# A change to a kernel

A Trainium2 kernel in raw Bass. Each change is traced through the code before it is run; then its result is given, and at the end why.

## The inputs

From the reference program:

~~~python
D_MODEL = 1024
BATCH = 1
SEQ = 256
DEPTH = 4
DEC_BATCH = 8
DEC_SEQ = 1
PAST_LEN = 256
PAGE_SIZE = 128
N_MIXERS = 3
N_LAYERS_A = (DEPTH + 2) // 3
N_LAYERS_B = (DEPTH + 1) // 3
N_LAYERS_C = DEPTH // 3
EPS = 1e-6
A_CHUNK = 128
A_HALF = 3 * D_MODEL
A_GROUPS = 8
A_GROUP_DIM = A_HALF // A_GROUPS
GLA_HEADS = 4
GLA_DK = D_MODEL // 2 // GLA_HEADS
GLA_DV = D_MODEL // GLA_HEADS
GLA_GATE_RANK = 16
GLA_GATE_NORM = 16.0
GLA_CHUNK = 64
GLA_PROJ = 2 * GLA_HEADS * GLA_DK + 2 * GLA_HEADS * GLA_DV + GLA_GATE_RANK
MOBA_HEADS = 16
MOBA_DH = D_MODEL // MOBA_HEADS
MOBA_BLOCK = 256
MOBA_TOPK = 3
MOBA_QBLK = 8
REL_BUCKETS = 32
REL_MAX_DIST = 128
D_FF = -(-8 * D_MODEL // (3 * 256)) * 256
kernel_name = "interleaved_sgu_gla_moba_decoder_step"
~~~

The reference program's inputs, by name, type and shape:

~~~text
x_prompt: float32 [1, 256, 1024]
x_sample: float32 [8, 1, 1024]
cache_k: float32 [1, 20, 128, 16, 64]
cache_v: float32 [1, 20, 128, 16, 64]
page_table: int32 [8, 2]
state_gla: float32 [1, 8, 4, 128, 256]
norm_mix: float32 [4, 1024]
norm_ffn: float32 [4, 1024]
norm_final: float32 [1024]
w_in_a: float32 [2, 1024, 6144]
ln_a_g: float32 [2, 3072]
ln_a_b: float32 [2, 3072]
w_s_a: float32 [2, 8, 128, 128]
b_s_a: float32 [2, 8, 128]
w_out_a: float32 [2, 3072, 1024]
w_in_b: float32 [1, 1024, 3088]
w_gate_b: float32 [1, 16, 512]
b_gate_b: float32 [1, 512]
gn_b: float32 [1, 256]
w_out_b: float32 [1, 1024, 1024]
w_in_c: float32 [1, 1024, 3072]
w_out_c: float32 [1, 1024, 1024]
rel_bias: float32 [32, 16]
w_up: float32 [4, 1024, 5632]
w_down: float32 [4, 2816, 1024]
~~~

## The kernel

This version passes the check below. Parts that the changes do not touch are left out, as marked.

~~~python
from contextlib import ExitStack
import concourse.bass as bass
from concourse import mybir
import numpy as np
F32 = mybir.dt.float32
F32R = mybir.dt.float32r
I32 = mybir.dt.int32
ALU = mybir.AluOpType
ACT = mybir.ActivationFunctionType
AX = mybir.AxisListType
P = 128
D = 1024
DC = D // P
SEQ = 256
NSAMP = 8
TOK = SEQ + NSAMP
NBLK = SEQ // P
DEPTH = 4
EPS = 1e-6
HALF = 3 * D
# ... lines 21 to 29 left out
NPAGES = 2
NPOOL = NSAMP * NPAGES * 5 // 4
BUCKETS = 32
MAXDIST = 128
STRIP = 3 * P - 1
NEG = -1e30
DFF = 2816
FC = DFF // P
KC = 8
PW = 256
SLOTS = 2
# ... lines 41 to 47 stand in the diff
def run_loop(eng, start, end, body, peel=False):
    if peel:
        body(start, True)
        start += 1
    if end - start == 1:
        body(start, False)
    elif start < end:
        with eng.Fori(start, end) as i:
            body(i, False)
# ... lines 57 to 60 left out
def chunk(tensor, m):
    return tensor[:, one(m), :].rearrange("p a t -> p (a t)")
class Steps:
    def __init__(self, sem, names):
        self.sem, self.names, self.at = sem, names, 0
# ... lines 66 to 73 left out
def make_plan():
    now = dict(piece=0, tile=0, norm=0, func=0, turn=0, act=0)
    phases = {}
    def add(name, **count):
# ... lines 78 to 80 left out
    add("load", tile=DC, norm=1)
    for layer in range(DEPTH):
        if layer % 3 == 0:
            add(("in", layer), piece=2 * HC // 2, tile=2 * HC, func=2 * HC, turn=HC)
            add(("mix", layer), act=HC)
            add(("out", layer), piece=4 * HC // KC, tile=DC, norm=1)
        else:
            turns = 2 * DC // 2 if layer % 3 == 1 else 3 * DC
            add(("in", layer), piece=3 * DC // 2, tile=3 * DC, func=turns, turn=turns)
            add(("mix", layer), act=DC)
            add(("out", layer), piece=DC // 2, tile=DC, norm=1)
        add(("up", layer), piece=FC, tile=2 * FC, func=FC, act=FC)
        add(("down", layer), piece=12, tile=DC, norm=int(layer < DEPTH - 1))
    add("final", tile=DC)
    return phases
def build(nc, A):
    ph = make_plan()
    with ExitStack() as ctx:
        def sem(name):
            return ctx.enter_context(nc.semaphore(name))
        allps = ctx.enter_context(nc.psum_tensor("banks", [P, 8, 512], F32))
        ps = [allps[:, b, :] for b in range(8)]
        SS = ps[4]
        TURN = [ps[5], ps[6]]
        start_of, top = {}, [16640]
        def sb(name, shape, dt=F32):
            size = int(np.prod(shape[1:])) * 4
            start_of[name] = top[0]
            top[0] += -(-size // 32) * 32
            return nc.alloc_sbuf_tensor_at(name, shape, dt, offset=start_of[name])
        def over(name, host, offset, shape, dt=F32):
            start_of[name] = start_of[host] + offset
            return nc.alloc_sbuf_tensor_at(name, shape, dt, offset=start_of[host] + offset)
        raw = sb("raw", [P, SLOTS, KC, PW])
        whi = sb("whi", [P, SLOTS, KC, PW], F32R)
        wlo = sb("wlo", [P, SLOTS, KC, PW], F32R)
        x = sb("x", [P, DC, TOK])
        xh = sb("xh", [P, DC, TOK], F32R)
        xl = sb("xl", [P, DC, TOK], F32R)
        xg = sb("xg", [P, 2, TOK])
        tbuf = sb("tbuf", [P, BANKS, TOK])
        gbuf = sb("gbuf", [P, BANKS, TOK])
        gs = sb("gs", [P, 2, TOK])
        abuf = sb("abuf", [P, 2, TOK])
# ... lines 125 to 131 stand in the diff
        own = sb("own", [P, NSAMP])
        head_of = sb("head_of", [P, MH])
        cols = sb("cols", [P, 70])
        w_rank = sb("w_rank", [P, DC, RANK])
        w_gate = sb("w_gate", [RANK, GH * DK])
        table = sb("table", [1, NSAMP * NPAGES], I32)
        lncols = sb("lncols", [P, 4 * HC])
        stats = sb("stats", [P, NBLK, 6, 6])
        moments = sb("moments", [P, NBLK, 2])
        lnstd = sb("lnstd", [P, NBLK])
        lninv = sb("lninv", [P, NBLK])
        lnshift = sb("lnshift", [P, NBLK])
        small = sb("small", [P, 16])
        eps = sb("eps", [P, 1])
        softs = sb("softs", [P, 2, 3, NBLK, 2])
        acth = sb("acth", [P, HC, TOK], F32R)
        actl = sb("actl", [P, HC, TOK], F32R)
        feat = sb("feat", [P, HC, TOK])
        vt = sb("vt", [P, NBLK, HALF])
        vts = sb("vts", [NSAMP, HALF])
        assert top[0] <= 229344, top[0]
        TAIL = DC * TOK * 4
        xin = over("xin", "vt", 0, [P, NBLK + 1, D])
        col_rows = over("col_rows", "vt", 4 * 3 * D, [70, P])
# ... lines 156 to 162 stand in the diff
        ws_bias = over("ws_bias", "acth", 8192, [P, GROUPS, P])
        ln_shift = over("ln_shift", "actl", HC * (TOK - P) * 4, [P, HC, P])
        ws_t = over("ws_t", "gs", 0, [P, GROUPS, P])
        vs = over("vs", "vts", 0, [P, NSAMP, HC])
        vs_mid = over("vs_mid", "vts", 768, [P, NSAMP, HC])
        vs_sq = over("vs_sq", "vts", 1536, [P, NSAMP, HC])
        vs_out = over("vs_out", "vts", 2304, [P, NSAMP, HC])
# ... lines 170 to 185 left out
        loga = over("loga", "acth", TAIL, [P, GH, TOK])
        zt = over("zt", "acth", TAIL + 4224, [P, GH, TOK])
        decay = [over("decay0", "acth", TAIL + 4224, [P, GH, SEQ]),
                 over("decay1", "acth", TAIL + 8448, [P, GH, SEQ])]
        level_mask = over("level_mask", "gs", 0, [P, len(LEVELS), P], I32)
        rank_hi = over("rank_hi", "acth", TAIL + 12544, [P, DC, RANK], F32R)
        rank_lo = over("rank_lo", "acth", TAIL + 13056, [P, DC, RANK], F32R)
        gl = over("gl", "acth", TAIL + 13568, [RANK, TOK])
        ea = over("ea", "acth", TAIL + 14624, [P, GH, NSAMP])
        states = over("states", "actl", TAIL, [P, NSAMP // 2, GH, DV])
        v_row = over("v_row", "tbuf", 0, [P, 2, D])
        v_scratch = nc.dram_tensor("sample_values", [NSAMP, D], F32)
# ... lines 198 to 203 left out
        head_std = over("head_std", "acth", TAIL, [P, GH, TOK])
        s_fin = over("s_fin", "acth", TAIL + 4224, [P, GH, DV])
        strip = over("strip", "acth", TAIL, [P, MH, 2 * P])
        pages = over("pages", "actl", TAIL, [P, PAGE_SLOTS, D])
        q_row = over("q_row", "acth", 0, [P, 2, D])
        prod = over("prod", "actl", 0, [P, 2, D])
        relb = over("relb", "gs", 0, [BUCKETS, NSAMP, MH])
# ... lines 211 to 217 stand in the diff
        sbias = over("sbias", "xl", 7200, [P, SEQ + 1])
        ext = over("ext", "xh", 0, [P, D])
        new_qk = over("new_qk", "xh", 4096, [P, DC, NSAMP])
        new_z = over("new_z", "xh", 4352, [P, NSAMP, DC, 2])
        new_own = over("new_own", "xh", 4864, [P, NSAMP])
        new_p = over("new_p", "xh", 4896, [NSAMP, P])
        sp_tok = over("sp_tok", "xh", 5408, [P, NPAGES, NSAMP, 2 * MH])
        scratch = nc.dram_tensor("bias_by_distance", [MH, STRIP + 1], F32)
        q_scratch = nc.dram_tensor("sample_queries", [NSAMP, D], F32)
        raw_landed = [sem(f"raw_landed{s}") for s in range(SLOTS)]
        w_hi = sem("w_hi")
        w_lo = sem("w_lo")
        mm_done = sem("mm_done")
        tile_made = sem("tile_made")
        bank_read = sem("bank_read")
        gained = sem("gained")
# ... lines 234 to 240 stand in the diff
        func_done = sem("func_done")
        turned = sem("turned")
        unturned = sem("unturned")
        gs_done = sem("gs_done")
        a_done = sem("a_done")
        ah_done = sem("ah_done")
        al_done = sem("al_done")
# ... lines 248 to 278 left out
        stored = sem("stored")
# ... lines 280 to 292 left out
        fin_landed = sem("fin_landed")
        STORES = []
        def store(eng, out, src):
            eng.dma_start(out, src).then_inc(stored, 16)
# ... lines 297 to 315 left out
        def stream(sp, name):
            pieces, step, n = pieces_of(name)
            base, per = ph[name]["piece"], len(pieces)
            def body(i, shift, between=None):
                for t, (w, c, k, col) in enumerate(pieces):
                    need(sp, w_lo, 2 * per * i + 2 * (base + t - SLOTS + 1))
                    at = i * step + (col + shift)
                    columns = slice(at, at + PW) if isinstance(at, int) else bass.ds(at, PW)
                    sp.dma_start(raw[:, t % SLOTS, 0:k, :], w[:, c:c + k, columns])\
                        .then_inc(raw_landed[t % SLOTS], 16)
                    if between is not None:
                        sp_keys(sp, between + per * i + t)
            if name[0] == "out" and name[1] % 3:
                body(0, 0, ph[name]["piece"] - ph[("in", 2)]["piece"] if name[1] == 2 else None)
                (sp_states if name[1] == 1 else sp_pages)(sp)
                body(1, 0)
            elif name == ("in", 2):
                for i in range(n):
                    body(i, 0, 0)
            elif name[0] == "in" and name[1] % 3 == 0:
                run_loop(sp, 0, n // 2, lambda i, f: body(i, HALF), peel=base == 0)
                run_loop(sp, n // 2, n, lambda i, f: body(i, -HALF))
            else:
                run_loop(sp, 0, n, lambda i, f: body(i, 0))
        def split_hi(act, landed, used, slot, half, k):
            act.wait_ge(raw_landed[slot], landed)
            need(act, mm_done, used)
# ... lines 343 to 351 left out
        def split_next(eng, name, i, t, half, last=False):
            pieces, base = pieces_of(name)[0], ph[name]["piece"]
# ... lines 354 to 357 left out
            at = base + t
# ... lines 359 to 364 left out
        def tile_mms(pe, bank, slot, half, chunks, rh, rl, c0, depth):
            side = slice(half * P, half * P + P)
            for c in chunks:
                pe.matmul(bank[:, 0:TOK], whi[:, slot, c, side], rh[:, c0 + c, :],
                          start=(c0 + c == 0), stop=False)
                pe.matmul(bank[:, 0:TOK], whi[:, slot, c, side], rl[:, c0 + c, :],
                          start=False, stop=False)
                mm = pe.matmul(bank[:, 0:TOK], wlo[:, slot, c, side], rh[:, c0 + c, :],
# ... lines 373 to 389 stand in the diff
            out = TURN[j % 2]
            for b in range(NBLK):
                pe.transpose(out[:, b * P:(b + 1) * P], gbuf[:, j, b * P:(b + 1) * P], ident[:, :])
            pe.transpose(out[0:NSAMP, SEQ:SEQ + P], gbuf[:, j, SEQ:TOK], ident[:, :])\
                .then_inc(turned, 1)
        def pe_project(pe, name, start, end, turns_from=None, new_norm=None):
            at = ph[name]
# ... lines 397 to 402 left out
            def body(i, first):
                for t in range(2):
                    for half in range(2):
                        pe.wait_ge(w_lo, 4 * i + (2 * (p0 + t) + half + 1))
                        j = 2 * t + half
                        need(pe, bank_read, t0 + 4 * i + j - BANKS + 1)
                        if first and new_norm is not None and j == 0:
                            for c in range(DC):
                                pe.wait_ge(xl_done, DC * new_norm + c + 1)
                                mm = tile_mms(pe, ps[j], t, half, [c], xh, xl, 0, DC)
                        else:
                            mm = tile_mms(pe, ps[j], t, half, range(KC), xh, xl, 0, DC)
                        mm.then_inc(mm_done, 1)
                        if first and new_norm is not None and j == 0:
                            sum_squares(pe, new_norm)
                        if turns_from is not None and not (first and j == 0):
                            turn(i, j - 1)
            run_loop(pe, start, end, body, peel=turns_from is not None or new_norm is not None)
            if turns_from is not None:
                turn(end - 1, BANKS - 1)
        def pe_out(pe, name):
            at = ph[name]
# ... lines 425 to 427 left out
            acts = ph[("mix", name[1])] if name[0] == "out" else ph[("up", name[1])]
            def body(i, first):
                for t, (_, c0, k, _) in enumerate(pieces):
                    panel = t // (per // 2)
                    for half in range(2):
                        pe.wait_ge(w_lo, 2 * per * i + (2 * (at["piece"] + t) + half + 1))
                        j = 2 * panel + half
                        if c0 == 0:
                            need(pe, bank_read, at["tile"] + 4 * i + j - BANKS + 1)
                        if first and panel == 0 and half == 0:
                            for c in range(k):
                                pe.wait_ge(al_done, acts["act"] + c0 + c + 1)
                                mm = tile_mms(pe, ps[j], t % SLOTS, half, [c], acth, actl, c0, depth)
                        else:
                            mm = tile_mms(pe, ps[j], t % SLOTS, half, range(k), acth, actl, c0, depth)
                        mm.then_inc(mm_done, 1)
            run_loop(pe, 0, steps, body, peel=True)
        def mm_value(name, i, j):
            pieces = pieces_of(name)[0]
            per, p0 = len(pieces), ph[name]["piece"]
            each = per // 2
            return 2 * per * i + (2 * p0 + 2 * each * (j // 2) + 2 * (each - 1) + j % 2 + 1)
        def new_chunk_vector(dve, norm, gain, m, j, tile, tile_wait, add):
            dve.wait_ge(*tile_wait)
            if add:
                dve.tensor_tensor(chunk(x, m), chunk(x, m), ps[j % BANKS][:, 0:TOK],
                                  ALU.add).then_inc(bank_read, 1)
            else:
                dve.tensor_copy(chunk(x, m), ps[j % BANKS][:, 0:TOK]).then_inc(bank_read, 1)
            if norm is None:
                return
            need(dve, xl_done, DC * norm + m - 1)
            dve.wait_ge(bank_read, tile + 1)
            dve.tensor_scalar(xg[:, j % 2, :], chunk(x, m),
                              cols[:, one(m + gain)], None, ALU.mult).then_inc(gained, 1)
        def new_chunk_lo(dve, norm, m, j):
            dve.wait_ge(xh_done, DC * norm + m + 1)
            dve.tensor_tensor(chunk(xl, m), xg[:, j % 2, :],
                              chunk(xh, m).bitcast(F32), ALU.subtract).then_inc(xl_done, 1)
        def new_chunk_scalar(act, norm, m, j):
            act.wait_ge(gained, DC * norm + m + 1)
            act.activation(chunk(xh, m), xg[:, j % 2, :], ACT.Copy)\
                .then_inc(xh_done, 1)
        def gain_of(name):
# ... lines 472 to 474 left out
            return DC * (DEPTH + layer) if kind == "out" else DC * (layer + 1)
        def has_norm(name):
            return name != ("down", DEPTH - 1)
        def vector_out(dve, name):
            at = ph[name]
            per = len(pieces_of(name)[0])
            norm = at["norm"] if has_norm(name) else None
            def body(i, last):
                for t in range(per):
                    for half in range(2):
                        whole = t % (per // 2) == per // 2 - 1
                        j = 2 * (t // (per // 2)) + half
                        if whole:
                            new_chunk_vector(dve, norm, gain_of(name), 4 * i + j, j,
                                             at["tile"] + 4 * i + j,
                                             (mm_done, mm_value(name, i, j)), True)
                        if half == 0:
                            split_next(dve, name, i, t, half, last)
                        if whole and norm is not None:
                            new_chunk_lo(dve, norm, 4 * i + j, j)
                        if half == 1:
                            split_next(dve, name, i, t, half, last)
            if norm is None:
                body(0, False)
                body(1, True)
            else:
                run_loop(dve, 0, 2, lambda i, f: body(i, False))
        def scalar_out(act, name):
            at = ph[name]
            per = len(pieces_of(name)[0])
            def body(i, last):
                for t in range(per):
                    for half in range(2):
                        if half == 0:
                            split_next(act, name, i, t, half, last)
# ... lines 510 to 515 stand in the diff
                body(0, False)
# ... lines 517 to 537 stand in the diff
            act.activation(rms[:, :], SS[:, 0:TOK], ACT.Sqrt, scale=1.0 / D, bias=eps[:, :])\
                .then_inc(rms_done, 1)
        def vector_rinv(dve, norm):
            dve.wait_ge(rms_done, norm + 1)
            dve.reciprocal(rinv[:, :], rms[:, :]).then_inc(rinv_done, 1)
            dve.wait_ge(rinv_done, norm + 1)
        def vector_up(dve, layer):
            name = ("up", layer)
            at = ph[name]
            f0, a0, g0 = at["func"], at["act"], FC * layer
            def act_lo(i, j):
                dve.wait_ge(ah_done, a0 + 2 * i + j + 1)
                dve.tensor_tensor(chunk(actl, 2 * i + j), abuf[:, j, :],
                                  chunk(acth, 2 * i + j).bitcast(F32), ALU.subtract)\
                    .then_inc(al_done, 1)
            def body(i, first):
                if first:
                    vector_rinv(dve, at["norm"] - 1)
                for j in range(2):
                    need(dve, func_done, f0 + 2 * i + j - 1)
                    dve.wait_ge(mm_done, mm_value(name, i, j))
                    dve.tensor_tensor(tbuf[:, j, :], ps[j][:, 0:TOK], rinv[:, :], ALU.mult)\
                        .then_inc(bank_read, 1)
                    split_next(dve, name, i, 0, j)
                for j in range(2):
                    dve.wait_ge(func_done, f0 + 2 * i + j + 1)
                    dve.tensor_tensor(gs[:, j, :], gbuf[:, j, :], rinv[:, :], ALU.mult)\
                        .then_inc(gs_done, 1)
                for j in range(2):
                    dve.wait_ge(gs_done, g0 + 2 * i + j + 1)
                    dve.wait_ge(mm_done, mm_value(name, i, 2 + j))
                    need(dve, al_done, a0 + 2 * i + j - 1)
                    dve.tensor_tensor(abuf[:, j, :], ps[2 + j][:, 0:TOK], gs[:, j, :], ALU.mult)\
                        .then_inc(bank_read, 1)
                    if j == 1:
                        act_lo(i, 0)
                    split_next(dve, name, i, 1, j)
                act_lo(i, 1)
            run_loop(dve, 0, FC // 2, body, peel=True)
        def scalar_up(act, layer):
            name = ("up", layer)
            at = ph[name]
            t0, a0, g0 = at["tile"], at["act"], FC * layer
# ... lines 581 to 586 stand in the diff
                    if not first:
                        act.wait_ge(gs_done, g0 + 2 * i + j - 1)
                    act.activation(gbuf[:, j, :], tbuf[:, j, :], ACT.Silu).then_inc(func_done, 1)
                for j in range(2):
                    split_next(act, name, i, 1, j)
                    act.wait_ge(bank_read, t0 + 4 * i + 2 + j + 1)
                    act.activation(chunk(acth, 2 * i + j), abuf[:, j, :], ACT.Copy)\
                        .then_inc(ah_done, 1)
            run_loop(act, 0, FC // 2, body, peel=True)
# ... lines 596 to 617 left out
        def pe_load(pe):
# ... lines 619 to 622 left out
            for m in range(DC):
                need(pe, bank_read, m - BANKS + 1)
# ... lines 625 to 632 left out
        def vector_load(dve):
            dve.memset(eps[:, :], EPS).then_inc(ones_done, 1)
            dve.memset(ones[:, :], 1.0).then_inc(ones_done, 1)
# ... lines 636 to 649 left out
        def scalar_load(act):
            for half in range(2):
                split_hi(act, 16, 0, 0, half, KC)
            for m in range(DC):
                new_chunk_scalar(act, 0, m, m)
                act.activation(x_sq[:, m, :], x[:, m, :], ACT.Square).then_inc(x_sq_done, 1)
            for half in range(2):
                split_hi(act, 16, 0, 1, half, KC)
        def vector_in(dve, name, start, end, whole=False, sum_keys=False, first_of_phase=False):
            at = ph[name]
            def body(i, first):
                for t in range(2):
                    if first and first_of_phase and t == 0:
                        vector_rinv(dve, at["norm"] - 1)
                    for j in (2 * t, 2 * t + 1):
                        dve.wait_ge(mm_done, mm_value(name, i, j))
                        out = chunk(feat, 4 * i + j) if whole else tbuf[:, j, :]
                        if not whole:
                            need(dve, func_done, at["func"] + 4 * i + j - BANKS + 1)
                        dve.tensor_tensor(out, ps[j][:, 0:TOK], rinv[:, :], ALU.mult)\
                            .then_inc(bank_read, 1)
                        split_next(dve, name, i, t, j % 2)
                        if sum_keys:
                            at_b = MH * NPAGES * (i + (-start)) + MH * (j // 2)
                            vector_sum_keys(dve, SUMS * (i + (-start)) + j, j % 2,
                                            bass.ds(at_b, MH), j % NPAGES)
            run_loop(dve, start, end, body, peel=first_of_phase)
        def scalar_in(act, name, start, end, func, turns=False, first_of_phase=False):
            at = ph[name]
# ... lines 679 to 694 left out
            def body(i, first):
                for t in range(2):
                    if first and first_of_phase and t == 0:
                        scalar_rms(act, at["norm"] - 1)
                    for j in (2 * t, 2 * t + 1):
                        split_next(act, name, i, t, j % 2)
                        if func is None:
                            continue
                        act.wait_ge(bank_read, at["tile"] + 4 * i + j + 1)
                        need(act, turned, 4 * (i + (-start)) + (at["turn"] + j - BANKS + 1))
                        act.activation(gbuf[:, j, :], chunk(feat, 4 * i + j), func)\
                            .then_inc(func_done, 1)
                        if turns and not (first and j == 0):
                            finish_turn(i, j - 1)
            if turns:
                need(act, stored, 16 * (0, 0, 1)[name[1]])
            run_loop(act, start, end, body, peel=turns or first_of_phase)
# ... lines 712 to 717 left out
        SGU_VECTOR = ["first_w", "first_b", "sum", "mid", "sq", "var", "inv", "hat", "gain", "out",
# ... lines 719 to 734 left out
        def pool_sgu(pool, layer):
            s = sgu_number(layer)
            at = ph[("in", layer)]
# ... lines 738 to 743 left out
            pool.affine_select(out=ws_nat[:, :, :], in_=ws_nat[:, :, :], compare_op=ALU.is_ge,
                               fill=0.0, base=0, pattern=[[0, GROUPS], [-1, P]],
# ... lines 746 to 751 left out
        def pe_sgu(pe, layer, new_norm):
            s = sgu_number(layer)
            at = ph[("in", layer)]
            vs_all = vs[:, :, :].rearrange("p b c -> p (b c)")
            W_BANKS = [ps[7], ps[4]]
            def turn(m):
                pe.wait_ge(func_done, at["func"] + m + 1)
                need(pe, unturned, 2 * (at["turn"] + m - 1))
# ... lines 760 to 764 left out
            def mix(c):
                g = c // GC
                pe.wait_ge(ln_scaled, 2 * LN_STEPS * s + 2 * (c * P // LN_COLS) + 2)
                need(pe, mix_read, HC * s + c - 1)
# ... lines 769 to 772 left out
            for i in range(2 * HC):
                slot, half, j = i // 2 % SLOTS, i % 2, i % BANKS
                pe.wait_ge(w_lo, 2 * at["piece"] + i + 1)
                need(pe, bank_read, at["tile"] + i - BANKS + 1)
# ... lines 777 to 797 left out
                if i == 12:
                    pe.wait_ge(ws_ready, 2 * (s + 1))
                    for h in range(2):
                        pe.matmul(W_BANKS[h][:, :], ones[:, 0:P],
                                  ws_t[:, 4 * h:4 * h + 4, :].rearrange("p g t -> p (g t)"),
                                  start=True, stop=True).then_inc(rows_summed, 1)
                if i == HC:
                    pe.wait_ge(row_sum_done, 2 * (s + 1))
                    pe.wait_ge(vs_done, HC * (s + 1))
                    sgu_t.did(pe.matmul(ps[7][:, 0:NSAMP * HC], ones[:, 0:P], vs_all, start=True,
                                        stop=True, skip_group_check=True), ("sum", s))
                if i == HC + 2:
                    sgu_v.wait(pe, ("sq", s))
                    sgu_t.did(pe.matmul(ps[7][:, NSAMP * HC:2 * NSAMP * HC], ones[:, 0:P],
# ... lines 812 to 822 left out
        def vector_sgu(dve, layer):
            s = sgu_number(layer)
            at, acts = ph[("in", layer)], ph[("mix", layer)]
# ... lines 826 to 836 left out
            def sample_step(n):
                if n == 0:
                    wt(dve, ("sum", s))
                    did(dve.tensor_reduce(vs_sum[:, :], ps[7][:, 0:NSAMP * HC]
                                          .rearrange("p (b c) -> p b c", b=NSAMP), AX.X, ALU.add),
                        ("sum", s))
                    wv(dve, ("sum", s))
                    did(dve.scalar_tensor_tensor(out=vs_mid[:, :, :], in0=per_sample(vs_sum),
                                                 scalar=-1.0 / HALF, in1=vs[:, :, :], op0=ALU.mult,
                                                 op1=ALU.add), ("mid", s))
                if n == 1:
                    wv(dve, ("mid", s))
                    did(dve.tensor_tensor(vs_sq[:, :, :], vs_mid[:, :, :], vs_mid[:, :, :], ALU.mult),
                        ("sq", s))
                if n == 2:
                    wt(dve, ("var", s))
                    did(dve.tensor_reduce(vs_var[:, :], ps[7][:, NSAMP * HC:2 * NSAMP * HC]
                                          .rearrange("p (b c) -> p b c", b=NSAMP), AX.X, ALU.add),
                        ("var", s))
                if n == 3:
# ... lines 857 to 859 left out
                    did(dve.tensor_tensor(vs_out[:, :, :], vs_mid[:, :, :], per_sample(vs_inv),
                                          ALU.mult), ("hat", s))
                    wv(dve, ("hat", s))
                    did(dve.tensor_tensor(vs_out[:, :, :], vs_out[:, :, :],
                                          per_chunk(lncols[:, gain0:gain0 + HC]), ALU.mult),
                        ("gain", s))
                    wv(dve, ("gain", s))
                    did(dve.tensor_tensor(vs_out[:, :, :], vs_out[:, :, :],
                                          per_chunk(lncols[:, bias0:bias0 + HC]), ALU.add),
                        ("out", s))
                if n == 4:
                    wv(dve, ("out", s))
                    did(dve.tensor_tensor(vs_mix[:, :, :], vs_out[:, :, :],
                                          per_chunk(first_w[:, :, :].rearrange("p g k -> p (g k)")),
                                          ALU.mult), ("scaled", s))
                    wv(dve, ("scaled", s))
                    did(dve.tensor_tensor(vs_mix[:, :, :], vs_mix[:, :, :],
                                          per_chunk(first_b[:, :, :].rearrange("p g k -> p (g k)")),
                                          ALU.add), ("mix", s))
            def unmix(c):
                dve.wait_ge(mix_made, HC * s + c + 1)
                dve.wait_ge(shift_done, HC * s + c + 1)
                dve.scalar_tensor_tensor(
                    out=prompt_cols(vt, c), in0=MIX[c % 2][:, 0:SEQ].rearrange("p (b t) -> p b t", b=NBLK),
                    scalar=lncols[:, gain0 + c:gain0 + c + 1],
                    in1=ln_shift[:, c:c + 1, :].broadcast_to([P, NBLK, P]), op0=ALU.mult,
                    op1=ALU.add).then_inc(mix_read, 1)
            def gate(c):
                dve.wait_ge(func_done, at["func"] + HC + c + 1)
                dve.wait_ge(mix_read, HC * s + c + 1)
                u = feat[:, c, 0:SEQ].rearrange("p (b t) -> p b t", b=NBLK)
                dve.tensor_tensor(u, u, prompt_cols(vt, c), ALU.mult).then_inc(gated, 1)
                if c % 4 == 3 and c < 4 * VS_GROUPS or c >= 4 * VS_GROUPS:
# ... lines 893 to 895 left out
                    us = feat[:, lo:c + 1, SEQ:TOK]
                    dve.tensor_tensor(us, us, vs_mix[:, :, lo:c + 1].rearrange("p b c -> p c b"),
                                      ALU.mult).then_inc(vs_gated, 1)
            def low(c):
                dve.wait_ge(ah_done, acts["act"] + c + 1)
                dve.tensor_tensor(actl[:, c, :], feat[:, c, :], acth[:, c, :].bitcast(F32),
# ... lines 902 to 904 left out
            for i in range(2 * HC):
# ... lines 906 to 934 left out
                dve.tensor_tensor(tbuf[:, j, :], ps[j][:, 0:TOK], rinv[:, :], ALU.mult)\
                    .then_inc(bank_read, 1)
# ... lines 937 to 961 left out
        def scalar_sgu(act, layer):
# ... lines 963 to 969 left out
            def high(c):
# ... lines 971 to 974 left out
                act.activation(acth[:, c, :], feat[:, c, :], ACT.Copy).then_inc(ah_done, 1)
            scalar_rms(act, at["norm"] - 1)
            if layer:
                act.wait_ge(stored, 16 * 5)
            highs = gates = 0
            unmixed = 0
            for i in range(2 * HC):
# ... lines 982 to 992 left out
                act.wait_ge(bank_read, at["tile"] + i + 1)
# ... lines 994 to 998 left out
                else:
                    act.activation(feat[:, i - HC, :], tbuf[:, j, :], ACT.Gelu).then_inc(func_done, 1)
# ... lines 1001 to 1036 left out
        def pe_final(pe):
            at = ph["final"]["tile"]
            for m in range(DC):
                pe.wait_ge(bank_read, at + m - BANKS + 1)
                pe.wait_ge(bank_read, ph[("down", DEPTH - 1)]["tile"] + m + 1)
# ... lines 1042 to 1046 left out
        def vector_final(dve):
            base = DC
            for m in range(DC):
                dve.wait_ge(tile_made, base + m + 1)
# ... lines 1051 to 1054 left out
                dve.tensor_copy(ytok[:, 0:NBLK, side],
                                bank[:, 0:SEQ].rearrange("p (b t) -> p b t", b=NBLK))\
                    .then_inc(bank_read, 1)
            dve.wait_ge(y_done, DC)
            dve.wait_ge(bank_read, ph["final"]["tile"] + DC)
# ... lines 1060 to 1064 left out
            for b in range(NBLK + 1):
# ... lines 1066 to 1068 left out
                dve.scalar_tensor_tensor(out=yout[0:n, b, :], in0=ytok[0:n, b, :],
                                         scalar=small[0:n, 8 + b:9 + b], in1=gain_fin[0:n, :],
                                         op0=ALU.mult, op1=ALU.mult).then_inc(y_done, 1)
        def scalar_final(act):
            act.wait_ge(bank_read, ph["final"]["tile"] + DC)
# ... lines 1074 to 1078 left out
            for b in range(NBLK + 1):
                n = P if b < NBLK else NSAMP
                act.wait_ge(fsq_done, b + 1)
                act.activation(small[0:n, 4 + b:5 + b], small[0:n, b:b + 1], ACT.Sqrt,
                               scale=1.0 / D, bias=eps[0:n, :]).then_inc(fstd_done, 1)
# ... lines 1084 to 1124 left out
        def pe_gate(pe):
# ... lines 1126 to 1134 left out
            pe.wait_ge(rms_done, ph[("in", 1)]["norm"])
# ... lines 1136 to 1139 left out
        def pe_gla(pe):
            w = gla_v.wait
            pe.wait_ge(bank_read, G0["tile"])
# ... lines 1143 to 1145 left out
            pe.wait_ge(unturned, 2 * (ph[("in", 1)]["turn"] + DC))
# ... lines 1147 to 1196 left out
            for h in range(GH):
                gla_s.wait(pe, f"sq{2 * h + 1}")
# ... lines 1199 to 1250 left out
        def vector_gla(dve):
            did, wt = gla_v.did, gla_t.wait
            dve.wait_ge(mm_done, 2 * ph[("out", 1)]["piece"])
# ... lines 1254 to 1302 left out
            for i in range(DC):
# ... lines 1304 to 1315 left out
                dve.tensor_tensor(abuf[:, i % 2, :], feat[:, DC + i, :], feat[:, 2 * DC + i, :],
                                  ALU.mult).then_inc(a_done, 1)
# ... lines 1318 to 1338 left out
        def scalar_rank(act):
            act.wait_ge(gate_landed, 32)
            act.wait_ge(mm_done, 2 * ph[("in", 1)]["piece"])
# ... lines 1342 to 1354 left out
        def scalar_decay(act):
            did = gla_s.did
            act.wait_ge(bank_read, ph[("in", 1)]["tile"] + DC)
# ... lines 1358 to 1400 left out
        def pool_gla(pool):
            did, wv, ws, wt = gla_g.did, gla_v.wait, gla_s.wait, gla_t.wait
            pool.wait_ge(mm_done, 2 * ph[("in", 1)]["piece"])
# ... lines 1404 to 1438 left out
            pool.wait_ge(stored, 16)
        def sp_states(sp):
            state = A["state_gla"][0].rearrange("b h k v -> k b h v")
            out = A["gla_state_sample"][0].rearrange("b h k v -> k b h v")
            sp.wait_ge(mm_done, 2 * ph[("in", 1)]["piece"])
            for b in range(4):
                sp.dma_start(states[:, b], state[:, b]).then_inc(state_landed[b], 16)
            sp.wait_ge(unturned, 2 * (ph[("in", 1)]["turn"] + DC))
# ... lines 1447 to 1508 left out
        def pool_moba(pool):
            pool.wait_ge(mm_done, 2 * IN2["piece"])
            pool.wait_ge(ss_done, IN2["norm"])
# ... lines 1512 to 1516 left out
            pool.dma_start(q_scratch.ap(), vts[:, 0:D]).then_inc(scratch_landed, 16)
            pool.wait_ge(scratch_landed, 16)
            for b in range(2):
                pool.dma_start(q_row[:, b, :], q_scratch.ap()[b:b + 1, :].broadcast_to([P, D]))\
                    .then_inc(q_landed[b], 16)
            for n in range(NPG):
                b = n // NPAGES
# ... lines 1524 to 1527 left out
                pool.tensor_tensor(prod[:, n % 2, :], pages[:, n % PAGE_SLOTS, :],
                                   q_row[:, b % 2, :], ALU.mult).then_inc(keys_multiplied, 1)
# ... lines 1530 to 1538 left out
                if n % NPAGES == NPAGES - 1 and b + 2 < NSAMP:
                    pool.wait_ge(keys_multiplied, n + 1)
                    pool.dma_start(q_row[:, b % 2, :], q_scratch.ap()[b + 2:b + 3, :]
                                   .broadcast_to([P, D])).then_inc(q_landed[b % 2], 16)
            pool.wait_ge(unturned, 2 * (IN2["turn"] + 3 * DC))
            for name, at in (("k_new", D), ("v_new", 2 * D)):
                store(pool, A[name + "_prompt"][0, 0].rearrange("(b p) h d -> p b (h d)", p=P),
                      vt[:, :, at:at + D])
                store(pool, A[name + "_sample"][0].rearrange("b o h d -> (b o) (h d)"),
                      vts[:, at:at + D])
# ... lines 1549 to 1558 left out
        def sp_pages(sp):
            sp.wait_ge(table_landed, 16)
            for n in range(NPG - 2, 2 * NPG):
# ... lines 1562 to 1566 left out
                else:
                    moba_t.wait(sp, f"pv{(page - PAGE_SLOTS) // NPAGES}")
# ... lines 1569 to 1577 left out
        def vector_sum_keys(dve, n, slot, column, page):
            dve.wait_ge(keys_multiplied, n + 1)
            dve.tensor_reduce(sc[:, page, column], prod[:, slot, :]
                              .rearrange("p (h d) -> p h d", h=MH), AX.X, ALU.add)\
                .then_inc(keys_summed, 1)
        def pe_moba(pe):
            did, wv, ws = moba_t.did, moba_v.wait, moba_s.wait
            pe.wait_ge(bank_read, M0["tile"])
            for k in range(MP + 4):
                if k < MP:
                    if k:
                        wv(pe, f"lb{k - 1}")
                    for e in range(2):
                        r = slice(DH * e, DH * e + DH)
                        pe.matmul(SB[:, e, 0:SEQ], feat[r, k, P:SEQ], feat[r, DC + k, 0:SEQ],
                                  start=True, stop=True, skip_group_check=True)
                        mm = pe.matmul(SB[:, e, SEQ:SEQ + P], feat[r, k, 0:P], feat[r, DC + k, 0:P],
                                       start=True, stop=True, skip_group_check=True)
                    did(mm, f"s{k}")
                if k >= 4:
                    b = k - 4
                    if b == 0:
                        wv(pe, "np")
                        ws(pe, "spt1")
                        for e in range(2):
                            pe.matmul(ACC[:, e, :], new_p[:, :],
                                      vts[:, 2 * D + e * 512:2 * D + (e + 1) * 512], start=True,
                                      stop=False, skip_group_check=True)
                    r = slice(32 * (b // 2), 32 * (b // 2) + 32)
                    for pg in range(NPAGES):
                        n = NPAGES * b + pg
                        pe.wait_ge(values_landed[n % PAGE_SLOTS], 16 * (n // PAGE_SLOTS + 1))
                        for e in range(2):
                            mm = pe.matmul(ACC[r, e, :], sp_tok[:, pg, b, :],
                                           pages[:, n % PAGE_SLOTS, e * 512:(e + 1) * 512],
                                           start=False, stop=(b % 2 == 1 and pg == NPAGES - 1),
# ... lines 1614 to 1626 left out
                if 2 <= k < MP + 2:
# ... lines 1628 to 1633 left out
                    for e in range(2):
                        h, r = 2 * g + e, slice(DH * e, DH * e + DH)
                        v = [vt[:, b, 2 * D + h * DH:2 * D + (h + 1) * DH] for b in range(NBLK)]
# ... lines 1637 to 1644 left out
                if k == 0:
# ... lines 1646 to 1648 left out
                    did(pe.matmul(MISC[:, 384:385], new_z[:, :, :, :].rearrange("p b c e -> p (b c e)"),
                                  ones[:, 0:1], start=True, stop=True, skip_group_check=True), "zn")
                if k == 2:
                    wv(pe, "bs")
                    pe.wait_ge(keys_summed, NPG)
                    for pg in range(NPAGES):
                        mm = pe.transpose(MISC[:, pg * P:(pg + 1) * P], sc[:, pg, :], ident[:, :])
                    did(mm, "sct")
                if k == 3:
                    wv(pe, "spn")
                    for pg in range(NPAGES):
# ... lines 1660 to 1669 left out
        def vector_moba(dve):
            did, wt, ws = moba_v.did, moba_t.wait, moba_s.wait
            scale = DH ** -0.5
            dve.wait_ge(mm_done, 2 * ph[("out", 2)]["piece"])
            did(dve.memset(sp_tok[:, :, :, :], 0.0), "spz")
            did(dve.tensor_tensor(new_qk[:, :, :], feat[:, 0:DC, SEQ:TOK], feat[:, DC:2 * DC, SEQ:TOK],
                                  ALU.mult), "nk")
            moba_v.wait(dve, "nk")
            for e in range(2):
                did(dve.tensor_scalar(new_z[:, :, :, e], new_qk[:, :, :].rearrange("p c b -> p b c"),
                                      halves[:, e:e + 1], None, ALU.mult), f"z{e}")
            dve.wait_ge(strip_landed, 16)
            for k in range(MP + 5):
                if 1 <= k <= MP:
# ... lines 1684 to 1687 left out
                    for n, (lo, hi) in enumerate(BLOCKS):
                        inverse = softs[:, i, 2, n, :].unsqueeze(2).broadcast_to([P, 2, hi - lo])
                        did(dve.tensor_tensor(logit[:, i, :, lo:hi], logit[:, i, :, lo:hi], inverse,
                                              ALU.mult), f"n{'ab'[n]}{g}")
                if 3 <= k < MP + 3:
                    g = k - 3
                    wt(dve, f"o{g}")
                    did(dve.tensor_copy(feat[:, g, 0:SEQ], OB[:, 0:SEQ]), f"oc{g}")
                if k < MP:
# ... lines 1697 to 1700 left out
                    for n, (lo, hi) in enumerate(BLOCKS):
                        did(dve.scalar_tensor_tensor(
                            out=logit[:, i, :, lo:hi], in0=SB[:, :, lo:hi], scalar=scale,
                            in1=by_key(k, hi - lo), op0=ALU.mult, op1=ALU.add), f"l{'ab'[n]}{k}")
# ... lines 1705 to 1711 left out
                if k < 2:
                    left = -(-SUMS_LEFT // 2)
                    for n in range(NPG)[NPG - SUMS_LEFT:][k * left:(k + 1) * left]:
                        b = n // NPAGES
                        vector_sum_keys(dve, n, n % 2, slice(b * MH, (b + 1) * MH), n % NPAGES)
                if k == 2:
                    wt(dve, "sct")
                    did(dve.scalar_tensor_tensor(
                        out=slog[:, 0:SEQ], in0=MISC[:, 0:SEQ], scalar=scale, in1=sbias[:, 0:SEQ],
                        op0=ALU.mult, op1=ALU.add), "sl")
                    did(dve.scalar_tensor_tensor(
                        out=slog[:, SEQ:SEQ + 1], in0=MISC[:, 384:385], scalar=scale,
                        in1=sbias[:, SEQ:SEQ + 1], op0=ALU.mult, op1=ALU.add), "sln")
# ... lines 1725 to 1727 left out
                if k == 3:
# ... lines 1729 to 1731 left out
                    did(dve.tensor_scalar(slog[:, :], slog[:, :], small[:, 2:3], None, ALU.mult),
                        "spn")
                    moba_v.wait(dve, "spn")
                    did(dve.tensor_scalar(new_own[:, :], own[:, :], slog[:, SEQ:SEQ + 1], None,
                                          ALU.mult), "own")
# ... lines 1737 to 1739 left out
                if k >= 5:
                    c = k - 5
                    ws(dve, f"hi{c}")
                    did(dve.tensor_tensor(actl[:, c, 0:SEQ], feat[:, c, 0:SEQ],
                                          acth[:, c, 0:SEQ].bitcast(F32), ALU.subtract), f"lo{c}")
            wt(dve, f"pv{NSAMP - 1}")
            did(dve.tensor_tensor(ext[:, :].rearrange("p (h d) -> p h d", h=MH),
                                  ACC[:, :, :].rearrange("p e (h d) -> p (e h) d", d=DH),
                                  head_of[:, :].unsqueeze(2).broadcast_to([P, MH, DH]), ALU.mult),
                "ext")
            wt(dve, "os")
            did(dve.tensor_copy(feat[:, 0:DC, SEQ:TOK], MISC[:, 0:DC * NSAMP]
                                .rearrange("p (c b) -> p c b", c=DC)), "os")
            dve.wait_ge(ah_done, M0["act"] + DC)
            dve.tensor_tensor(actl[:, 0:DC, SEQ:TOK], feat[:, 0:DC, SEQ:TOK],
                              acth[:, 0:DC, SEQ:TOK].bitcast(F32), ALU.subtract).then_inc(al_done, DC)
        def scalar_moba(act):
            did, wt, wv = moba_s.did, moba_t.wait, moba_v.wait
            for k in range(MP + 4):
# ... lines 1759 to 1777 left out
                if k == 3:
                    wt(act, "pnt")
                    for e in range(2):
                        did(act.activation(
                            sp_tok[:, :, e::2, MH * e:MH * e + MH],
                            MISC[:, 0:SEQ].rearrange("p (g b e h) -> p g b e h", g=NPAGES, e=2, h=MH)
                            [:, :, :, e, :], ACT.Copy), f"spt{e}")
                if k >= 4:
                    c = k - 4
                    wv(act, f"oc{c}")
                    did(act.activation(acth[:, c, 0:SEQ], feat[:, c, 0:SEQ], ACT.Copy), f"hi{c}")
            wv(act, "os")
            act.activation(acth[:, 0:DC, SEQ:TOK], feat[:, 0:DC, SEQ:TOK], ACT.Copy)\
# ... lines 1791 to 1793 left out
        def _(sp):
            sp_input(sp)
            for layer in range(DEPTH):
                for kind in ("in", "out", "up", "down"):
                    stream(sp, (kind, layer))
        @block.gpsimd
        def _(pool):
            pool_setup(pool)
            for layer in range(DEPTH):
                if layer % 3 == 0:
                    pool_sgu(pool, layer)
                elif layer % 3 == 1:
                    pool_gla(pool)
                else:
                    pool_moba(pool)
                if layer == DEPTH - 1:
# ... lines 1810 to 1818 stand in the diff
        @block.scalar
        def _(act):
            scalar_setup(act)
            scalar_load(act)
            for layer in range(DEPTH):
                name = ("in", layer)
                if layer % 3 == 0:
                    scalar_sgu(act, layer)
# ... lines 1827 to 1839 left out
                scalar_out(act, ("down", layer))
            scalar_final(act)
        @block.tensor
        def _(pe):
            pe_load(pe)
            for layer in range(DEPTH):
                name = ("in", layer)
                new_norm = ph[name]["norm"] - 1
# ... lines 1848 to 1861 left out
                pe_project(pe, ("up", layer), 0, FC // 2, new_norm=ph[("up", layer)]["norm"] - 1)
                pe_out(pe, ("down", layer))
            pe_final(pe)
        @block.vector
        def _(dve):
            vector_load(dve)
            for layer in range(DEPTH):
# ... lines 1869 to 1884 left out
                vector_out(dve, ("down", layer))
# ... lines 1886 to 1911 left out
_OUTS = [("y_prompt", (1, SEQ, D)), ("y_sample", (NSAMP, 1, D)),
# ... lines 1913 to 1931 left out
~~~

## The check

Each version is built for the chip and then run in the instruction-level simulator with its race detector on. The run must end, and the outputs must be finite and agree with the reference within bounds. A version can fail by a data race, a semaphore race, a deadlock, NaN or inf, wrong values, a read of memory that it has not written, or a refusal by the build. The simulator fills memory that was never written with NaN and refuses most reads of bytes that still belong to an earlier tile.

## Change 1, to the kernel above

~~~diff
--- before.py
+++ after.py
@@ -41,7 +41,6 @@
 BANKS = 4
 PAGE_SLOTS = 4
 NORM_STEPS = 4
-SQ_STEPS = 2 * DC + 1
 def need(eng, sem, value):
     if not isinstance(value, int) or value > 0:
         eng.wait_ge(sem, value)
@@ -125,7 +124,7 @@
         rms = sb("rms", [P, TOK])
         rinv = sb("rinv", [P, TOK])
         sqsum = sb("sqsum", [P, TOK])
-        sq = sb("sq", [P, TOK])
+        sc_room = sb("sc_room", [P, TOK])
         ones = sb("ones", [P, SEQ])
         ident = sb("ident", [P, P])
         halves = sb("halves", [P, 2])
@@ -156,7 +155,7 @@
         ln_rows = over("ln_rows", "vt", 4 * 3 * D + 512, [4 * HC, P])
         ytok = over("ytok", "vt", 0, [P, NBLK + 1, D])
         yout = over("yout", "acth", 0, [P, NBLK + 1, D])
-        gain_fin = over("gain_fin", "feat", 0, [P, D])
+        gain_fin = over("gain_fin", "feat", TAIL, [P, D])
         x_sq = over("x_sq", "feat", 0, [P, DC, TOK])
         ws_nat = over("ws_nat", "acth", 0, [P, GROUPS, P])
         row_sum = over("row_sum", "acth", 4096, [P, GROUPS, P])
@@ -211,7 +210,7 @@
         of_strip = over("of_strip", "gs", 512, [BUCKETS, STRIP + 1])
         rows = over("rows", "gs", 2048, [MH, STRIP + 1])
         of_past = over("of_past", "sqsum", 0, [BUCKETS, SEQ + 1])
-        sc = over("sc", "sq", 0, [P, NPAGES, P])
+        sc = over("sc", "sc_room", 0, [P, NPAGES, P])
         logit = over("logit", "tbuf", 0, [P, 2, 2, 3 * P])
         prob_t = over("prob_t", "xl", 0, [P, 2, 2, 3 * P])
         slog = over("slog", "xl", 6144, [P, SEQ + 1])
@@ -234,7 +233,6 @@
         xh_done = sem("xh_done")
         xl_done = sem("xl_done")
         x_sq_done = sem("x_sq_done")
-        sq_done = sem("sq_done")
         ss_done = sem("ss_done")
         rms_done = sem("rms_done")
         rinv_done = sem("rinv_done")
@@ -373,17 +371,12 @@
                                start=False, stop=(c0 + c == depth - 1))
             return mm
         def sum_squares(pe, norm):
-            if norm == 0:
-                pe.wait_ge(x_sq_done, DC)
-                for c in range(DC):
-                    mm = pe.matmul(SS[:, 0:TOK], ones[:, 0:P], x_sq[:, c, :], start=(c == 0),
-                                   stop=(c == DC - 1))
-                mm.then_inc(ss_done, 1)
-                return
-            pe.wait_ge(sq_done, SQ_STEPS * norm)
+            pe.wait_ge(x_sq_done, DC * (norm + 1))
             need(pe, rms_done, norm)
-            pe.matmul(SS[:, 0:TOK], ones[:, 0:P], sqsum[:, :], start=True, stop=True)\
-                .then_inc(ss_done, 1)
+            for c in range(DC):
+                mm = pe.matmul(SS[:, 0:TOK], ones[:, 0:P], x_sq[:, c, :], start=(c == 0),
+                               stop=(c == DC - 1))
+            mm.then_inc(ss_done, 1)
         def turn_tile(pe, turn, func, j):
             pe.wait_ge(func_done, func + 1)
             need(pe, unturned, 2 * (turn - 1))
@@ -510,6 +503,8 @@
                         if has_norm(name) and t % (per // 2) == per // 2 - 1:
                             j = 2 * (t // (per // 2)) + half
                             new_chunk_scalar(act, at["norm"], 4 * i + j, j)
+                            act.activation(chunk(x_sq, 4 * i + j), chunk(x, 4 * i + j), ACT.Square)\
+                                .then_inc(x_sq_done, 1)
                         if half == 1:
                             split_next(act, name, i, t, half, last)
             if not has_norm(name):
@@ -517,21 +512,6 @@
                 body(1, True)
             else:
                 run_loop(act, 0, 2, lambda i, f: body(i, False))
-        def pool_squares(pool, name):
-            at = ph[name]
-            norm = at["norm"]
-            base = SQ_STEPS * (norm - 1)
-            need(pool, ss_done, norm)
-            pool.memset(sqsum[:, :], 0.0).then_inc(sq_done, 1)
-            for_tiles = at["tile"]
-            def body(m, first):
-                pool.wait_ge(bank_read, m + (for_tiles + 1))
-                pool.tensor_tensor(sq[:, :], chunk(x, m), chunk(x, m), ALU.mult)\
-                    .then_inc(sq_done, 1)
-                pool.wait_ge(sq_done, 2 * m + (base + 2))
-                pool.tensor_tensor(sqsum[:, :], sqsum[:, :], sq[:, :], ALU.add).then_inc(sq_done, 1)
-                pool.wait_ge(sq_done, 2 * m + (base + 3))
-            run_loop(pool, 0, DC, body)
         def scalar_rms(act, norm):
             act.wait_ge(ss_done, norm + 1)
             need(act, rinv_done, norm)
@@ -581,6 +561,8 @@
             def body(i, first):
                 if first:
                     scalar_rms(act, at["norm"] - 1)
+                    if layer == 1:
+                        act.wait_ge(stored, 16)
                 for j in range(2):
                     split_next(act, name, i, 0, j)
                     act.wait_ge(bank_read, t0 + 4 * i + j + 1)
@@ -1810,9 +1792,6 @@
                     pool.wait_ge(al_done, ph[("mix", layer)]["act"] + HC)
                     pool.dma_start(gain_fin[:, :], A["norm_final"].rearrange("(o d) -> o d", o=1)
                                    .broadcast_to([P, D])).then_inc(fin_landed, 16)
-                pool_squares(pool, ("out", layer))
-                if layer < DEPTH - 1:
-                    pool_squares(pool, ("down", layer))
             pool_final(pool)
             pool.wait_ge(stored, 16 * len(STORES))
             pool.wait_ge(vs_stored, 16 * 4)
~~~

### Trace

1. Hunks in order.
- `SQ_STEPS` goes.
- The `sq` buffer becomes `sc_room`, same shape.
- `gain_fin` moves in `feat` from offset 0 to `TAIL`.
- `sc` is laid over `sc_room`.
- `sq_done` goes.
- `sum_squares` always runs eight matmuls over `x_sq` into `SS` (bank 4), after `x_sq_done`.
- `scalar_out` adds a Square from `x` into `x_sq`.
- `pool_squares` and its two calls go.
- `scalar_up` gains `act.wait_ge(stored, 16)` in layer 1.

2. Space. `sc_room` is [128, 264] F32, 1056 bytes, as `sq` was, so `top` is unchanged. `sc` needs 2*128*4 = 1024 bytes and fits. `TAIL` = 8*264*4 = 8448. `gain_fin` covers feat bytes 8448 to 12544, inside 24*1056 = 25344. `x_sq` covers 0 to 8448, so the two only touch at the boundary.

3. Do the counts of `x_sq_done` match? `scalar_load` gives 8 for norm 0. `scalar_out` adds one for each of `4 * i + j`: i=0 gives 0..3, i=1 gives 4..7, so 8 per norm. Norm 1 (out 0) waits for 16, norm 2 (down 0) for 24, and the last, norm 7 (out 3), for 64. down 3 has no norm, so it issues no Square, and no `sum_squares` expects one. The count closes. The semaphore has ACT alone as producer.

4. The Square's inputs. `new_chunk_scalar` first does `act.wait_ge(gained, DC * norm + m + 1)`. DVE increments `gained` after waiting `bank_read` for its own write of that x chunk, so x is ready. The next write of that chunk is the following out or down phase, after `mm_done`. PE reaches those matmuls only after waiting all eight squares in `sum_squares`, so write-after-read is ordered. The operands are plain SBUF fp32 and legal for ScalarE; the dynamic index uses `chunk`, as the xh write beside it does.

5. Could a Square overwrite feat chunks 0..7 while someone still reads them? In out 0 and out 3, `low(c)` on DVE reads feat and then feeds `al_done`; `high(c)` is on ACT. The first output tile needs every `al_done` before its last `mm_done`, and `gained` follows that. In layer 2, `lo{c}` and the final sample subtraction come before `al_done` rises by `DC`; PE reads feat for scores before the probabilities that lead there. In layer 1 DVE's product into `abuf` comes earlier in the same chain. The rest of GLA's feat readers are in left-out lines. In down phases chunks 0..7 of feat have no printed user but `x_sq`.

6. Could a Square overwrite `x_sq` while PE reads the previous norm? ACT ran `scalar_rms` for that norm in the phase before, with `act.wait_ge(ss_done, norm + 1)`, and the last of the eight matmuls carries that increment; the Trainium skill states that matmuls complete in program order. Closed.

7. Does the following phase write feat before PE has read `x_sq`? In layer 1 `vector_in` with `whole` writes `feat`, but its peeled first trip runs `vector_rinv`, behind `rms_done`, behind `ss_done`. `scalar_sgu` starts with `scalar_rms` before its Gelu into feat. Ordered by semaphores in both.

8. Bank 4. The first matmul has `start=(c == 0)`, the other seven accumulate, none interleaved with another group. `need(pe, rms_done, norm)` holds it until ACT has read the previous sum. Moba or SGU users of bank 4 on DVE finished before `gained`, and ACT's before its own Squares, so waiting for eight squares covers them. No collision appears.

9. Is there a cycle? PE finishes tile 0 of the next phase, then waits the eighth square. ACT issues that Square right after xh chunk 7, with no extra wait, and xh chunk 7 was already needed by tile 0. ACT reaches `scalar_rms` only later. No new cycle.

10. Waits lost with `pool_squares`. Pool formerly joined each norm after norm 0, so Pool's earlier work preceded the up phase. In layer 1 `pool_gla` ends with `pool.wait_ge(stored, 16)`, protecting the outgoing store of `s_fin`, which lies at acth `TAIL + 4224`, chunks 12 on. `scalar_up` rewrites those chunks at i=6. The new `act.wait_ge(stored, 16)` stands in the peeled trip before any acth write. Is that wait met by another increment? The next printed stores are `pool_moba`'s, after `unturned` of layer 2, far later; `need(act, stored, 16 * 1)` and `16 * 5` agree with one store in layer 1. It closes.

11. The other Pool phases. After `pool_moba`, its stores read `vt` and `vts`; the up phase writes neither, and `scalar_sgu` waits `stored` at 80. Pool's reads of `pages` are consumed through `keys_summed` by DVE before out 2. `pool_gla` and `pool_moba` open on `mm_done` for their own phase. `pool_sgu` for layer 3 no longer waits down 2's `bank_read` before touching `ws_nat` in acth; its opening lines 738 to 743 are left out, though `at` is fetched there. The completion of the `states` stores is also in left-out lines.

12. `gain_fin`. Its DMA follows `al_done` for all of layer 3's mix, so chunks 8 to 11 of feat have been read by `high` and `low`. Nothing printed writes them later, and `vector_final` has `fin_landed`. `of_past` keeps `sqsum`, which no longer has another user.

13. Weighing. No certain fault appears. The riskiest new access is ACT's Square into feat chunks 0..7, closed by `act.wait_ge(gained, ...)` behind the `al_done` chain; the lost Pool ordering of `s_fin` is closed by `act.wait_ge(stored, 16)`. The residual risk is ordering in left-out Pool lines, a data race if any. The forecast is a pass.

Verdict before the run: it passes the check (chance of passing: 83 in 100).

### Result

The version passed the check. It also gave the right result on a Trainium2 chip.

## Why change 1 passed

A near version failed with a data race:

~~~text
RaceCondition: Single-core race (core 0)
WRITE(x_sq_93) without proper synchronization with prior op WRITE(gain_fin_92) that updates fin_landed to 16, but this WRITE only waited on fin_landed >= 0. The prior op is SDMA packets on SWDGE queue 0 (qPoolDynamic) engines 0,1,2,3,4,5,6,7,8,9,10,11,12,13,14,15 (#37 on engine 0).
Prior Instruction I-1503 :  PL DMACopy wait:S[al_done]>=130 out=[dt.float32@gain_fin_92_set:[[1024, 128], [1, 1024]]] in=[dt.float32@in_norm_final_set:[[0, 128], [1, 1024]]] queue=qPoolDynamic mode=Copy oob_is_err=True cce_op=AluOpType.bypass single_packet=False ant_dge_precooked=False  update:S[fin_landed]+=16
[cut]
~~~

From that version to this one:

~~~diff
--- before.py
+++ after.py
@@ -156,5 +156,5 @@
         ytok = over("ytok", "vt", 0, [P, NBLK + 1, D])
         yout = over("yout", "acth", 0, [P, NBLK + 1, D])
-        gain_fin = over("gain_fin", "feat", 0, [P, D])
+        gain_fin = over("gain_fin", "feat", TAIL, [P, D])
         x_sq = over("x_sq", "feat", 0, [P, DC, TOK])
         ws_nat = over("ws_nat", "acth", 0, [P, GROUPS, P])
~~~

The easiest place to break it is `feat`. Before the change only `scalar_load` wrote `x_sq`, so `gain_fin` could share offset 0. Now `scalar_out` writes `chunk(x_sq, 4 * i + j)` in every normed phase, and PE reads all eight chunks.

In layer 3 Pool starts the `gain_fin` DMA once `al_done` reaches 130 (106 before that mix, plus 24). The Squares of `("out", 3)` follow `al_done` through `mm_done` and `gained`, yet nothing orders them with the DMA's landing. The line that keeps this right is `over("gain_fin", "feat", TAIL, [P, D])`. `TAIL` is 8 * 264 * 4 = 8448, so `x_sq` fills bytes 0 to 8447 and `gain_fin` 8448 to 12543, within 25344.

The near version differs only in placing `gain_fin` at 0. Its message names that pair: a write of `x_sq_93` against the DMA I-1503 into `gain_fin_92`, with `fin_landed >= 0`. The write is likely a Square of `("out", 3)`, since `("down", 3)` has no norm. 4096 bytes reach into chunks 0 to 3. The rule, that two unordered writes may not share bytes, comes from the message; that the bytes no longer meet comes from the code.

The trace in hindsight. Step 2 decided it: its byte ranges for `gain_fin` and `x_sq` recount correctly, and step 12 adds the earlier `feat` readers. Neither step says that the DMA and the Squares of `("out", 3)` are unordered. Step 13 names the Square into `feat` chunks 0..7 as the riskiest access, but it weighs that write against the `al_done` chain and not against this DMA.

Step 5 (GLA's readers of `feat`), step 8 (the consumers of bank 4), step 10 (the store of `s_fin`), step 11 (the opening of `pool_sgu`, the `states` stores) and step 12 ("`vector_final` has `fin_landed`") rest on left-out lines. The pass shows that the race detector found no fault there; the chip's right result is a separate run.

To carry over. When a buffer that was written once at load is rewritten in later phases, list every overlay on its bytes. A DMA into such an overlay must be ordered with the new writes or moved to bytes they do not touch.
